# A change to a kernel

A Trainium2 kernel in Tile for eight cores. Each change is traced through the code before it is run; then its result is given, and at the end why.

## The inputs

From the reference program:

~~~python
D_MODEL = 1024
BATCH = 1
SEQ = 128
DEPTH = 2
DEC_BATCH = 1
DEC_SEQ = 512
PAST_LEN = 128
GRID_W = 64
CONV_W = 512
N_HEADS = 8
HEAD_DIM = 64
ATTN_W = N_HEADS * HEAD_DIM
POOL_W = 512
POOL_SIZES = (2, 4, 8, 16)
POOL_GROUP = POOL_W // len(POOL_SIZES)
N_BRANCH = 3
BRANCH_W = 512
WIN_H_MAX = 8
WIN_W = 16
Q_BLK_W = 16
K_BAND_W = Q_BLK_W + WIN_W
CTX_Q_BLOCK = 128
D_FF = 2816
CONV_K = 3
EPS = 1e-6
IN_W = 3 * CONV_W + 3 * ATTN_W + POOL_W + N_BRANCH * D_MODEL
kernel_name = "hybrid_diffusion_prefix_trunk_step"
F32 = jnp.float32
_drawn_inputs = setup_float32
def setup_float32(seed: int = 0) -> dict:
    key = jax.random.key(0)
    ks = jax.random.split(key, 24)
    nrm = jax.random.normal
    D = D_MODEL
    return {
        "x_prompt": nrm(ks[0], (BATCH, SEQ, D), F32),
        "x_sample": nrm(ks[1], (DEC_BATCH, DEC_SEQ, D), F32),
        "cache_kv": nrm(ks[2], (DEC_BATCH, DEPTH, 2, N_HEADS, PAST_LEN, HEAD_DIM), F32),
        "c": nrm(ks[3], (DEC_BATCH, D), F32),
        "c_ctx": nrm(ks[4], (D,), F32),
        "w_mod": nrm(ks[5], (DEPTH, D, 6 * D), F32) * (0.5 * D ** -0.5),
        "b_mod": nrm(ks[6], (DEPTH, 6 * D), F32) * 0.02,
        "g_norm1": 1.0 + 0.02 * nrm(ks[7], (DEPTH, D), F32),
        "g_norm2": 1.0 + 0.02 * nrm(ks[8], (DEPTH, D), F32),
        "w_in": nrm(ks[9], (DEPTH, D, IN_W), F32) * D ** -0.5,
        "conv_w": nrm(ks[10], (DEPTH, CONV_K, CONV_W), F32) * CONV_K ** -0.5,
        "rpb": nrm(ks[11], (DEPTH, N_HEADS, 2 * WIN_H_MAX - 1, 2 * WIN_W - 1), F32) * 0.1,
        "pool_w": nrm(ks[12], (DEPTH, len(POOL_SIZES), POOL_GROUP, POOL_GROUP), F32) * POOL_GROUP ** -0.5,
        "pool_scale": 1.0 + 0.02 * nrm(ks[13], (DEPTH, POOL_W), F32),
        "w_branch": nrm(ks[14], (DEPTH, N_BRANCH, BRANCH_W, D), F32) * BRANCH_W ** -0.5,
        "w_out": nrm(ks[15], (DEPTH, D, D), F32) * D ** -0.5,
        "ffn_w_up": nrm(ks[16], (DEPTH, D, 2 * D_FF), F32) * D ** -0.5,
        "ffn_conv": nrm(ks[17], (DEPTH, CONV_K, D_FF), F32) * CONV_K ** -0.5,
        "ffn_w_down": nrm(ks[18], (DEPTH, D_FF, D), F32) * D_FF ** -0.5,
        "g_final": 1.0 + 0.02 * nrm(ks[19], (D,), F32),
    }
def setup_float32(seed=0):
    import zlib
    import numpy as np
    out = dict(_drawn_inputs(seed))
    spreads = {}
    factors = {'cache_kv': 3.418,
     'g_norm1': 2.813,
     'g_norm2': 6.731,
     'rpb': 23.856,
     'pool_scale': 8.0,
     'g_final': 8.174}
    for name, (base, spread) in spreads.items():
        noise = np.random.default_rng([zlib.crc32(name.encode()), seed]).standard_normal(out[name].shape)
        drawn = base * np.exp(spread * noise) if base else spread * noise
        out[name] = __import__('jax').numpy.asarray(drawn.astype(out[name].dtype))
    for name, factor in factors.items():
        out[name] = (out[name] * factor).astype(out[name].dtype)
    return out
def setup_inputs():
    return {k: jnp.asarray(v).astype(jnp.bfloat16) for k, v in setup_float32(0).items()}
~~~

## The kernel

This version passes the check below. Parts that the changes do not touch are left out, as marked.

~~~python
import numpy as np
import ml_dtypes
import concourse.bass as bass
from concourse import mybir
ALL = ("core_a", "core_b", "hbm")
F32 = mybir.dt.float32
BF = mybir.dt.bfloat16
ACT = mybir.ActivationFunctionType
ALU = mybir.AluOpType
AX = mybir.AxisListType
G8 = [list(range(8))]
D = 1024
# ... lines 13 to 54 left out
def kernel(tc, ins, outs):
    import contextlib
    nc = tc.nc
    V, A, T = nc.vector, nc.scalar, nc.tensor
# ... lines 59 to 62 left out
    flip_tab = nc.inline_tensor(np.ascontiguousarray(np.eye(128, dtype=np.float32)[::-1]).astype(ml_dtypes.bfloat16), name="fliptab")
    rpb_pad = nc.dram_tensor("rpb_pad", [1024], BF)
    es = contextlib.ExitStack()
    with es:
        cp = es.enter_context(tc.sbuf_pool(name="const", bufs=1))
        wp = es.enter_context(tc.sbuf_pool(name="work", bufs=2))
        w1 = es.enter_context(tc.sbuf_pool(name="work1", bufs=1))
# ... lines 70 to 73 left out
        def psum_mm():
            return pmm.tile([128, 512], F32, name="mm")
        def psum_at():
            return pat.tile([128, 512], F32, name="at")
        def mm(out, lhsT, rhs, start, stop):
            return T.matmul(out, lhsT=lhsT, rhs=rhs, start=start, stop=stop, skip_group_check=True)
        AG = "R p f -> S p R f"
# ... lines 81 to 85 left out
        def exch(items, stream):
            with tc.collective(replica_groups=G8, shared_outs=[d for d, _, _ in items], sems=len(items), stream=stream) as cc:
                for k, (d, s, pat_) in enumerate(items):
                    sz = {"sizes": {"p": 16}} if "(p g)" in pat_ else {}
                    n = cc.remote_dma_broadcast_einops(d, s, remote_sem=cc.sems[k], repeat=pat_, **sz)
                    chain(nc.cur_bb.bb.instructions[-1])
                    cc.wait_inc(cc.sems[k], n, acquire=[d])
        def reduce_scatter(dst, src, stream):
            with tc.collective(replica_groups=G8, shared_outs=[dst], shared_ins=[src], sems=1, stream=stream) as cc:
                n = cc.remote_dma_broadcast_einops(dst, src, remote_sem=cc.sems[0], reduce="R p S f -> S p f", op=ALU.add)
# ... lines 96 to 98 left out
        def load(out, in_, depth=3, after=None):
# ... lines 100 to 108 left out
        A.dma_start(out=cR[0:1, :], in_=ins["c"][:, :])
        A.dma_start(out=cR[1:2, :], in_=ins["c_ctx"].rearrange("(o d) -> o d", o=1))
        ident = cp.tile([128, 128], BF, name="ident")
        A.dma_start(out=ident[:], in_=ident_tab[:, :])
        B2 = cp.tile([96, 128], BF, name="B2")
        A.dma_start(out=B2[:], in_=ins["b_mod"].rearrange("l (j d) -> (l j) d", d=128))
        R = cp.tile([64, 128], BF, name="R")
        V.memset(R[:], 0.0)
        A.dma_start(out=R[0:8, :], in_=ins["g_norm1"][0].rearrange("(k p) -> k p", p=128))
# ... lines 118 to 120 left out
        for q in range(2):
            load_wmod(0, q, depth=4)
        S, P = Stream(), Stream()
        xn = xp.tile([128, 5, 1024], BF, name="xall", offset=0)
        for t in range(4):
            load(xn[:, t, :], ins["x_sample"][0, t * 128:(t + 1) * 128, :], depth=4)
        load(xn[:, 4, :], ins["x_prompt"][0], depth=4)
        pid = nc.sync.partition_id()
        flip = cp.tile([128, 128], BF, name="flip")
# ... lines 130 to 132 left out
        def load_small():
            nc.sync.dma_start(out=R[9:11, :], in_=ins["g_norm2"][:, :])
            nc.sync.dma_start(out=R[11:12, :], in_=ins["g_final"].rearrange("(o d) -> o d", o=1))
            fc = ins["ffn_conv"].rearrange("l t d -> (l t) d")
            for m in range(3):
                w = 128 if m < 2 else 96
                nc.sync.dma_start(out=R[12 + 6 * m:18 + 6 * m, :w], in_=fc[:, m * 128:m * 128 + w])
# ... lines 140 to 146 stand in the diff
            st.h = cp.tile([128, 8, n], BF, name="h" + nm)
            st.u = [cp.tile([128, n + 2], BF, name="u%d" % m + nm) for m in range(3)]
            for t in st.u:
                nc.gpsimd.memset(t[:, 0:1], 0.0)
                nc.gpsimd.memset(t[:, n + 1:n + 2], 0.0)
            st.hm = cp.tile([64, n + 2], BF, name="hm" + nm)
            nc.gpsimd.memset(st.hm[:, 0:1], 0.0)
            nc.gpsimd.memset(st.hm[:, n + 1:n + 2], 0.0)
        wmf = wmod[0][:].rearrange("p j d -> p (j d)")
        xgs = [{k: wmf[:, o_:o_ + 8 * w_].rearrange("p (r f) -> p r f", r=8) for k, o_, w_ in (("A", 0, 256), ("B", 2048, 256), ("P", 4096, 128))},
               {k: cp.tile([128, 8, w_], BF, name="xg" + k)[:] for k, w_ in (("A", 258), ("B", 254), ("P", 128))}]
        ones = cp.tile([128, 128], BF, name="ones")
        V.memset(ones[:], 1.0)
        win, wbr, wout, wup, wdn, wp2, wb2, ckv, wbp, E, bmt = [], [], [], [], [], [], [], [], [], [], []
        for l in range(2):
            win.append(cp.tile([128, 8, 832], BF, name="win%d" % l))
            wbr.append(cp.tile([128, 2, 4, 128], BF, name="wbr%d" % l))
            wout.append(cp.tile([128, 8, 128], BF, name="wout%d" % l))
            wup.append(cp.tile([128, 8, 2, 352], BF, name="wup%d" % l))
            wdn.append(cp.tile([128, 3, 1024], BF, name="wdn%d" % l))
            wp2.append(wp2[0] if l else w1.tile([128, 4, 128], BF, name="wp2"))
            wb2.append(wb2[0] if l else w1.tile([128, 4, 128], BF, name="wb2"))
            ckv.append(cp.tile([128, 2, 64], BF, name="ckv%d" % l))
            wbp.append(cp.tile([128, 8, 128], BF, name="wbp%d" % l))
            E.append(cp.tile([128, 8, 48], BF, name="E%d" % l))
            bmt.append([cp.tile([128, 8, 32], BF, name="bm%d%d" % (l, v)) for v in range(3)])
        def load_win(l, secs, **kw):
            wi = ins["w_in"][l].rearrange("(k p) c -> p k c", p=128)
            for s in secs:
                if s < 7:
                    off = {0: 256, 3: 320, 1: 0, 4: 64, 2: 128, 5: 192, 6: 384}[s]
                    load(win[l][:, :, off:off + 64], wi[:, :, bass.ds(pid * 64 + s * 512, 64)], **kw)
                else:
                    b = s - 7
                    load(win[l][:, :, 448 + b * 128:576 + b * 128], wi[:, :, bass.ds(pid * 128 + 3584 + b * 1024, 128)], **kw)
                kw.pop("after", None)
# ... lines 183 to 190 left out
        def load_out(l, **kw):
            load(wout[l][:], ins["w_out"][l].rearrange("(k p) c -> p k c", p=128), **kw)
# ... lines 193 to 198 left out
        def load_dn(l, **kw):
            wd = ins["ffn_w_down"][l]
            for m in range(3):
                w = 128 if m < 2 else 96
                load(wdn[l][:w, m, :], wd[m * 128:m * 128 + w, :], **kw)
# ... lines 204 to 210 stand in the diff
            base = 32 + l * 465
# ... lines 212 to 224 stand in the diff
        load(xo[:, 0:4, :], ins["x_sample"][0, :, bass.ds(pid * 128, 128)].rearrange("(t p) d -> p t d", p=128))
        load(xo[:, 4, :], ins["x_prompt"][0, :, bass.ds(pid * 128, 128)])
        load_branch(0)
        load_out(0)
        pc = psum_at()
        pcb = pc[:].bitcast(BF)
        T.transpose(pcb[:, 0:2], cR[:, :], ident[0:2, 0:2])
# ... lines 232 to 235 left out
        V.tensor_scalar(cth[:], cth[:], 1.0, 0.5, ALU.add, ALU.mult)
# ... lines 237 to 240 left out
        msum, mod, av, gtv, shb, mg8 = [], [], [], [], [], []
        for l in range(2):
            msum.append(cp.tile([128, 6, 8, 2], F32, name="msum%d" % l))
            mod.append(cp.tile([128, 6, 2], F32, name="mod%d" % l))
            av.append(cp.tile([128, 2, 2], F32, name="av%d" % l))
            gtv.append(cp.tile([128, 2], F32, name="gtv%d" % l))
            shb.append(cp.tile([128, 2, 8, 2], BF, name="shb%d" % l))
            mg8.append(mg8[0] if l else [cp.tile([128, 8, 32], F32, name="mg8a"), cp.tile([128, 8, 64], F32, name="mg8b")])
        pidv = nc.vector.partition_id()
        def mods_send(l, q):
            ps = psum_at()
            lo, hi = (0, 16) if q == 0 else (16, 48)
            for jk in range(lo, hi):
                mm(ps[:, 2 * (jk - lo):2 * (jk - lo) + 2], wmod[l][:, jk, :], cT[:], True, True)
            w = 2 * (hi - lo)
            mp = w1.tile([128, w], F32, name="mp%d" % q)
            V.tensor_copy(mp[:], ps[:, 0:w])
            exch([(mg8[l][q][:], mp[:], AG)], "M")
        def mods_recv(l, q):
            lo, hi = (0, 16) if q == 0 else (16, 48)
            ms = msum[l][:].rearrange("p j k s -> p (j k s)")[:, 2 * lo:2 * hi]
            V.tensor_reduce(ms, mg8[l][q][:].rearrange("p r c -> p c r"), axis=AX.X, op=ALU.add)
            mj = msum[l][:].rearrange("p j k s -> p (j k) s")[:, lo:hi, :]
            V.tensor_tensor(mj, mj, bT[:, 48 * l + lo:48 * l + hi].unsqueeze(2).broadcast_to([128, hi - lo, 2]), ALU.add)
        def mods_own(l):
            V.tensor_copy(mod[l][:].unsqueeze(2), msum[l][:, :, bass.ds(pidv, 1), :])
            for i in range(2):
                g = C[:, G1O:G1O + 1] if i == 0 else C[:, G2O + l:G2O + l + 1]
                if (l, i) != (0, 0):
                    V.tensor_scalar(av[l][:, i, :], mod[l][:, 1 + 3 * i, :], 1.0, g, ALU.add, ALU.mult)
                    V.tensor_copy(shb[l][:, i, :, :], msum[l][:, 3 * i, :, :])
            V.tensor_scalar(gtv[l][:], mod[l][:, 2, :], 0.5, None, ALU.mult)
        bias = [[cp.tile([128, 6, 2], F32, name="bias%d%d" % (l, i)) for i in range(2)] for l in range(2)]
# ... lines 274 to 276 left out
        def make_bias(l, i):
# ... lines 278 to 292 left out
            else:
                pv = ps[:, 0:12].rearrange("p (h t s) -> p h t s", h=2, t=3)
# ... lines 295 to 297 left out
        def make_pool_w(l):
# ... lines 299 to 335 left out
        def norm_x(st, key, lo, hi, a):
            n = hi - lo
            x = st.x[:, lo:hi]
            A.activation(sqb[key][:, :n], x, ACT.Square)
            xa = w1.tile([128, 258], BF, name="xa" + key)
            V.tensor_scalar(xa[:, :n], x, a, None, ALU.mult)
            return xa
        def norm_send(q_, key, n, xa):
            nb = (n + 127) // 128
            ps = psum_at()
            for q in range(nb):
                mm(ps[:, q:q + 1], sqb[key][:, 128 * q:128 * q + 128], ones[:, 0:1], True, True)
            row = w1.tile([128, 3], F32, name="row" + key)
            V.tensor_copy(row[:, :nb], ps[:, 0:nb])
            exch([(sss[q_][key][:, :, 0:nb], row[:, 0:nb], AG), (xgs[q_][key][:, :, :n], xa[:, :n], AG)], key)
        def norm_stats(q_, key, n):
            nb = (n + 127) // 128
            tot = wp.tile([128, 3], F32, name="ntot")
            V.tensor_reduce(tot[:, :nb], sss[q_][key][:, :, 0:nb].rearrange("p r q -> p q r"), axis=AX.X, op=ALU.add)
            y = newton_rsqrt(tot[:, :nb], nb, 1.0 / D)
            dgs = w1.tile([128, NB[key], 128], BF, name="dgs" + key)
            for q in range(nb):
                w = min(128, n - 128 * q)
                V.tensor_scalar(dgs[:, q, :w], ident[:, :w], y[:, q:q + 1], None, ALU.mult)
            return dgs
        def norm_apply(q_, st, key, lo, hi, dgs):
# ... lines 362 to 370 left out
        def gemm(ps, lhs, rhs, ks=8):
            for k in range(ks):
                r = mm(ps, lhs(k), rhs(k), k == 0, k == ks - 1)
            return r
        def sm_head(ps, ncols):
            nmx = wp.tile([128, 1], F32, name="nmx")
            V.tensor_reduce(nmx[:], ps[:, :ncols], axis=AX.X, op=ALU.max, negate=True)
            pr = wp.tile([128, 384], BF, name="pr")
            sm = wp.tile([128, 1], F32, name="smx")
            A.activation(pr[:, :ncols], ps[:, :ncols], ACT.Exp, bias=nmx[:], accum_out=sm[:])
            return pr, sm
        def sm_norm(sm):
            rc = wp.tile([128, 1], F32, name="rc")
            V.reciprocal(rc[:], sm[:])
            dg = wp.tile([128, 128], BF, name="dg")
            V.tensor_scalar(dg[:], ident[:], rc[:], None, ALU.mult)
            return dg
        def sm_tr(pr, dg, ncols):
            pp = psum_at()
            for t in range(ncols // 128):
                mm(pp[:, t * 128:(t + 1) * 128], pr[:, t * 128:(t + 1) * 128], dg[:], True, True)
            pT = wp.tile([128, 384], BF, name="pT")
            A.copy(pT[:, :ncols], pp[:, :ncols])
            return pT
        def win_sec(st, l, ps, s, lo, hi, p0=0):
            return gemm(ps[:, p0 + lo:p0 + hi], lambda k: win[l][:, k, s * 128:s * 128 + 128], lambda k: st.h[:, k, lo:hi])
        def region(st, nm, shape, off):
            return xp.tile(shape, BF, name=nm, offset=off)
        def conv_y(st, l, pbq, q0):
# ... lines 400 to 403 left out
            cv = w1.tile([64, n], BF, name="cv" + nm)
# ... lines 405 to 408 left out
        def pool_pz(st, l, ps, c0):
            for t in range(st.nt):
                for k in range(8):
                    mm(ps[:, c0 + t * 64:c0 + (t + 1) * 64], st.h[:, k, t * 128:(t + 1) * 128], win[l][:, k, 384:448], k == 0, k == 7)
        def pool_band(st, pzs):
            n = st.n
            pd = psum_mm()
            tb = 0 if st.i == 0 else 4
            for t in range(st.nt):
                lo, hi = max(0, 128 * t - 8), min(n, 128 * t + 136)
                mm(pd[0:64, lo:hi], pzs[:, t, :], btab[:, tb + t, 0:hi - lo], t == 0, t == st.nt - 1)
            pl = w1.tile([128, n // 2], BF, name="pl" + st.nm)
            for hf in range(2):
                A.copy(pl[64 * hf:64 * hf + 64, :], pd[0:64, hf * (n // 2):(hf + 1) * (n // 2)])
            return pl
        def pool_proj(st, l, plg, outs_):
            for r in range(8):
                for hf in range(2):
                    mm(outs_[hf], wbp[l][64 * hf:64 * hf + 64, r, :], plg[64 * hf:64 * hf + 64, r, :], r == 0, r == 7)
        HALF = "R (p g) f -> S (R p) g f"
        def gates(st, l, b_):
            n, i, nm = st.n, st.i, st.nm
# ... lines 431 to 458 stand in the diff
                load_dn(1)
            vb = w1.tile([128, 4, 8, 32], BF, name="vb")
            pa_ = phv[64:128, :]
            for j0 in range(2):
# ... lines 463 to 487 stand in the diff
                sc = psum_at()
                mm(sc[:, 0:256], flip[:], bmt[l][v][:].rearrange("p a b -> p (a b)"), True, False)
                ql = qT[64:128, 128 * j:128 * j + 128]
                kr = ck[64:128, :].rearrange("p (r c) -> p r c", c=64)[:, :, kb:kb + 32]
# ... lines 492 to 589 stand in the diff
            V.tensor_tensor(m1[:], t2[:], t0[:], ALU.add)
            p1 = psum_mm()
            for q in range(2):
                for a in range(4):
                    mm(p1[:].rearrange("p (r c) -> p r c", r=8)[:, :, 32 * q:32 * q + 32], wbr[l][:, 1, a, :],
                       S.atg[q][:, a, :].rearrange("p (r c) -> p r c", r=8), a == 0, a == 3)
            t1 = w1.tile([128, 512], BF, name="gt1S")
            m2 = w1.tile([128, 512], BF, name="m2S")
            mgs = []
            for q, s_ in enumerate((slice(0, 258), slice(258, 512))):
                w_ = s_.stop - s_.start
                V.scalar_tensor_tensor(t1[:, s_], S.g[1][:, s_], 1.0, p1[:, s_], ALU.add, ALU.mult)
                V.tensor_tensor(m2[:, s_], m1[:, s_], t1[:, s_], ALU.add)
# ... lines 603 to 608 stand in the diff
            for o in copsP:
                o()
            cgP = region(P, "cgP", [128, 4, 128], 22592)
            plgP = region(P, "plgP", [128, 8, 64], 23616)
            atgP = region(P, "atgP", [128, 4, 128], 24640)
            exch([(plgP[:], plP[:], AG), (atgP[:], atP[:], HALF), (cgP[:], cvP[:], HALF)], "P")
            for b_ in range(3):
# ... lines 616 to 636 stand in the diff
            ts = []
            for b_ in (2, 1, 0):
                t = w1.tile([128, 128], BF, name="gt%dP" % b_)
                if b_ < 2:
                    V.scalar_tensor_tensor(t[:], P.g[b_][:], 1.0, pq[:, b_ * 128:(b_ + 1) * 128], ALU.add, ALU.mult)
                else:
                    V.scalar_tensor_tensor(t[:, 0:64], P.g[b_][:, 0:64], 1.0, pq[:, 256:320], ALU.add, ALU.mult)
                    V.scalar_tensor_tensor(t[:, 64:128], P.g[b_][:, 64:128], 1.0, pq2[:, 320:384], ALU.add, ALU.mult)
                ts.append(t)
            m1P = w1.tile([128, 128], BF, name="m1P")
            V.tensor_tensor(m1P[:], ts[0][:], ts[1][:], ALU.add)
            m2P = w1.tile([128, 128], BF, name="m2P")
# ... lines 649 to 663 stand in the diff
            st, ulo, uhi, lo, hi = CH[key]
            n, i, b = hi - lo, st.i, bias[l][1]
            acts = []
            for m in range(3):
                w = 128 if m < 2 else 96
                pu = psum_mm()
                r = gemm(pu[:w, :uhi - ulo], lambda k: wup[l][:, k, 0, m * 128:m * 128 + w], lambda k: st.h[:, k, ulo:uhi])
                u = st.u[m]
                A.activation(u[:w, 1 + ulo:1 + uhi], pu[:w, :uhi - ulo], ACT.Identity, bias=b[:w, m, i:i + 1])
                pv = psum_mm()
                gemm(pv[:w, :n], lambda k: wup[l][:, k, 1, m * 128:m * 128 + w], lambda k: st.h[:, k, lo:hi])
                cw = lambda t: C[0:w, FCV + 6 * m + 3 * l + t:FCV + 1 + 6 * m + 3 * l + t]
                t0 = wp.tile([128, 258], BF, name="t0")
                V.tensor_scalar(t0[:w, :n], u[:w, lo:hi], cw(0), None, ALU.mult)
                V.scalar_tensor_tensor(t0[:w, :n], u[:w, lo + 1:hi + 1], cw(1), t0[:w, :n], ALU.mult, ALU.add)
                V.scalar_tensor_tensor(t0[:w, :n], u[:w, lo + 2:hi + 2], cw(2), t0[:w, :n], ALU.mult, ALU.add)
                ge = wp.tile([128, 258], BF, name="ge")
                A.activation(ge[:w, :n], t0[:w, :n], ACT.Gelu_apprx_tanh)
                ac = w1.tile([128, 256], BF, name="ac%d%s" % (m, key))
                V.scalar_tensor_tensor(ac[:w, :n], pv[:w, :n], b[:w, 3 + m, i:i + 1], ge[:w, :n], ALU.add, ALU.mult)
                acts.append(ac)
                if m == 0:
                    first[key] = r
# ... lines 687 to 709 stand in the diff
        def ffn_res(l, key):
            st, _, _, lo, hi = CH[key]
            if key != "B":
                st.x2 = w1.tile([128, st.n], F32, name="x2" + st.nm)
            V.scalar_tensor_tensor(st.x2[:, lo:hi], st.dst[key][:], mod[l][:, 5, st.i:st.i + 1], st.x[:, lo:hi], ALU.mult, ALU.add)
        fin_pending = []
        def final_send(st, t, key):
            sl = slice(t * 128, (t + 1) * 128)
            xf = wp.tile([128, 128], BF, name="xf")
            V.tensor_scalar(xf[:], st.x2[:, sl], C[:, GFO:GFO + 1], None, ALU.mult)
            sq = wp.tile([128, 128], BF, name="sqf")
            A.activation(sq[:], st.x2[:, sl], ACT.Square)
            px = psum_at()
            mm(px[:, 256:257], sq[:], ones[:, 0:1], True, True)
            T.transpose(px[:].bitcast(BF)[:, 0:128], xf[:], ident[:])
# ... lines 725 to 745 left out
        ptb = pt[:].bitcast(BF)
# ... lines 747 to 764 left out
        def half_t(q, kp):
            px = psum_at() if kp % 2 else psum_mm()
            for kk in range(2):
                for t in range(2):
                    k = 2 * kp + kk
                    mm(px[:, kk * 256 + t * 128:kk * 256 + (t + 1) * 128], xn[:, 2 * q + t, k * 128:(k + 1) * 128], dg0[:, 2 * q + t, :], True, True)
            return px
        def half_e(q, kp, px, eng):
            for kk in range(2):
                k = 2 * kp + kk
                o_, i_ = S.h[:, k, 256 * q:256 * q + 256], px[:, kk * 256:kk * 256 + 256]
                if eng == "A":
                    A.activation(o_, i_, ACT.Identity, bias=sh(k, 0), scale=a0[:, k, 0:1])
                else:
                    V.tensor_scalar(o_, i_, a0[:, k, 0:1], sh(k, 0), ALU.mult, ALU.add)
# ... lines 780 to 784 left out
        mods_recv(0, 0)
        V.scalar_tensor_tensor(a0[:], msum[0][:, 1, :, :], 1.0, C[:, G1F:G1F + 8].unsqueeze(2).broadcast_to([128, 8, 2]), ALU.add, ALU.mult)
        pA = [half_t(0, kp) for kp in range(4)]
        for kp in range(4):
# ... lines 789 to 798 stand in the diff
                px = psum_at()
                for kk in range(4):
                    k = 4 * hf + kk
                    mm(px[:, kk * 128:(kk + 1) * 128], xn[:, 4, k * 128:(k + 1) * 128], dg0[:, 4, :], True, True)
                for kk in range(4):
                    k = 4 * hf + kk
                    if hf:
                        A.activation(P.h[:, k, :], px[:, kk * 128:(kk + 1) * 128], ACT.Identity, bias=sh(k, 1), scale=a0[:, k, 1:2])
                    else:
                        V.tensor_scalar(P.h[:, k, :], px[:, kk * 128:(kk + 1) * 128], a0[:, k, 1:2], sh(k, 1), ALU.mult, ALU.add)
        def late_consts():
            pt2 = psum_at()
# ... lines 811 to 817 stand in the diff
            for st, t0_ in ((S, 0), (P, 4)):
                px = psum_at()
                pxb = px[:].bitcast(BF)
                for t in range(st.nt):
# ... lines 822 to 850 stand in the diff
                    load_win(1, (1, 4, 2, 5, 0, 3, 6, 7, 8, 9), depth=2)
# ... lines 852 to 862 stand in the diff
            if l == 0:
# ... lines 864 to 878 stand in the diff
                ffn_res(0, "B")
# ... lines 880 to 896 stand in the diff
                final_send(S, 2, "B0")
                final_send(S, 3, "B1")
                final_recv()
                ffn_res(1, "P")
                final_send(P, 0, "P0")
                for _ in range(3):
                    final_recv()
~~~

## The check

Each version is built for the chip and then run in the instruction-level simulator with its race detector on. The run must end, and the outputs must be finite and agree with the reference within bounds. A version can fail by a data race, a semaphore race, a deadlock, NaN or inf, wrong values, a read of memory that it has not written, or a refusal by the build. The simulator fills memory that was never written with NaN and refuses most reads of bytes that still belong to an earlier tile. Tile gives a tile its slot at its first write; tiles of one tag take their slots in the order in which the code first writes them, while other ready work may be reordered; a deadlock over slots is found when the kernel is built. The race detector takes semaphore waits and drains, with what follows from them, as order. Queue order serves between TensorE's matmuls and transposes, except in the row-tile case below; on another engine it does not order a compute instruction's write after an earlier compute instruction's read, whatever the distance. It also counts as data races, when nothing orders them, two engines on one PSUM bank and 32-partition quadrant, reads included; two matmuls from different row tiles of one tiling mode into one bank and quadrant; and two Pool instructions in which different Q7 cores both read or both write the same 16 partitions, the cores being counted from each operand's start partition. A wait on an engine's compute instruction covers its earlier compute instructions. Most reads of SBUF or PSUM bytes last written under another tensor's name are refused, padding included.

## Change 1, to the kernel above

~~~diff
--- before.py
+++ after.py
@@ -140,7 +140,6 @@
             nc.sync.dma_start(out=R[30:38, :], in_=ins["pool_scale"].rearrange("l (g e) -> (l g) e", g=4))
             nc.sync.dma_start(out=R[38:44, :64], in_=ins["conv_w"].rearrange("l t d -> (l t) d"))
             nc.sync.dma_start(out=R[8:9, :], in_=ins["g_norm1"][1:2, bass.ds(pid * 128, 128)])
-            nc.sync.dma_start(out=flip[:], in_=flip_tab[:, :])
         G1F, G1O, G2O, GFO, FCV, PSC, CVW = 0, 8, 9, 11, 12, 30, 38
         for st, n, i, nm in ((S, 512, 0, "S"), (P, 128, 1, "P")):
             st.n, st.i, st.nm, st.nt = n, i, nm, n // 128
@@ -204,7 +203,7 @@
                 kw.pop("after", None)
         load_win(0, (1, 4, 2, 5, 0, 3), depth=4)
         nc.sync.dma_start(out=rpb_pad[:].rearrange("(o f) -> o f", o=1), in_=rp1[:])
-        load_win(0, (6,), depth=4)
+        load_win(0, (6, 9), depth=4)
         mtab = cp.tile([128, 3, 32], BF, name="mtab")
         nc.sync.dma_start(out=mtab[:].rearrange("p a b -> p (a b)"), in_=mask_tab[:, :])
         def load_E(l):
@@ -212,13 +211,15 @@
             for r in range(8):
                 src = bass.AP(rpb_pad, base + r * 31 - 16, [[1, 16], [31, 8], [1, 48]])
                 nc.sync.dma_start(out=E[l][16 * r:16 * r + 16, :, :], in_=src)
+        nc.sync.dma_start(out=flip[:], in_=flip_tab[:, :])
         load_E(0)
         btab = cp.tile([128, 5, 144], BF, name="btab")
         pidh = nc.sync.snap(pid // 2)
         load(btab[:].rearrange("p a b -> p (a b)"), pool_tab[bass.ds(pidh, 1), :, :].rearrange("o p f -> (o p) f"))
         load_ckv(0)
-        load_win(0, (9, 7, 8), depth=4)
+        load_win(0, (7,), depth=4)
         load_small()
+        load_win(0, (8,), depth=4)
         for q in range(2, 6):
             load_wmod(0, q, depth=4)
         xo = win[1][:].rearrange("p k c -> p (k c)")[:, 0:640].rearrange("p (t d) -> p t d", t=5)
@@ -431,28 +432,48 @@
             pg = psum_mm()
             g = w1.tile([128, n], BF, name="g%d" % b_ + nm)
             st.g[b_] = g
-            def piece(ks):
+            def piece(ks, lo=0, hi=n):
                 for k in ks:
-                    mm(pg[:, :n], win[l][:, k, 448 + b_ * 128:576 + b_ * 128], st.h[:, k, :], k == 0, k == 7)
+                    mm(pg[:, lo:hi], win[l][:, k, 448 + b_ * 128:576 + b_ * 128], st.h[:, k, lo:hi], k == 0, k == 7)
             def fin():
                 A.activation(g[:], pg[:, :n], ACT.Tanh, bias=hb[l][:, b_, i:i + 1], scale=0.5)
             return piece, fin
-        def mixer(l, norm_b, norm_p, mid):
+        def mixer(l, norm_b, norm_p, hooks):
+            run = lambda k: hooks.get(k, lambda: None)()
             b = bias[l][0]
-            pck, phv, pbq = psum_mm(), psum_mm(), psum_mm()
+            S.g, P.g = [None] * 3, [None] * 3
+            pck, pbq, phv = psum_mm(), psum_mm(), psum_mm()
             cb = 256
             win_sec(S, l, pck, 0, 0, cb)
+            if l == 0:
+                norm_b[0]()
+            win_sec(S, l, pbq, 2, 0, cb)
             win_sec(S, l, phv, 1, 0, cb)
-            win_sec(S, l, pbq, 2, 0, cb)
-            norm_b()
+            if l == 0:
+                norm_b[1]()
+            else:
+                norm_b()
+            ga, fa = gates(S, l, 2)
+            if l == 1:
+                ga(range(8), 0, cb)
             r = win_sec(S, l, pck, 0, cb, 512)
+            ck = w1.tile([128, 512], BF, name="ckS")
+            A.activation(ck[:], pck[:], ACT.Identity, bias=b[:, 0, 0:1])
             if l == 0:
                 load_up(0, after=r)
                 load_dn(0)
                 load_E(1)
                 make_biasmask(1)
-            ck = w1.tile([128, 512], BF, name="ckS")
-            A.activation(ck[:], pck[:], ACT.Identity, bias=b[:, 0, 0:1])
+                norm_p()
+            win_sec(S, l, pbq, 2, cb, 512)
+            qT = w1.tile([128, 512], BF, name="qTS")
+            V.tensor_scalar(qT[64:128, :].rearrange("p (j r q) -> p r j q", j=4, r=8),
+                            pbq[64:128, :].rearrange("p (r j q) -> p r j q", r=8, j=4), b[64:128, 2, 0:1], 0.125, ALU.add, ALU.mult)
+            ptv = psum_at()
+            pvb = ptv[:].bitcast(BF)
+            T.transpose(pvb[0:64, 512:640], ckv[l][:, 0, :], ident[:])
+            ktc = w1.tile([128, 128], BF, name="ktc")
+            V.tensor_copy(ktc[64:128, :], pvb[0:64, 512:640])
             r = win_sec(S, l, phv, 1, cb, 512)
             if l == 1:
                 load_up(1, after=r)
@@ -463,25 +484,6 @@
                 o_ = vb[64:128, j0::2, :, :]
                 i_ = bass.AP(pa_.tensor, pa_.offset + 8 * j0, [list(pa_.ap[0]), [24, 2], [64, 8], [1, 32]])
                 A.activation(o_, i_, ACT.Identity, bias=b[64:128, 1, 0:1])
-            win_sec(S, l, pbq, 2, cb, 512)
-            norm_p()
-            V.scalar_tensor_tensor(S.hm[:, 1:513], phv[0:64, :], b[0:64, 1, 0:1], ck[0:64, :], ALU.add, ALU.mult)
-            qT = w1.tile([128, 512], BF, name="qTS")
-            V.tensor_scalar(qT[64:128, :].rearrange("p (j r q) -> p r j q", j=4, r=8),
-                            pbq[64:128, :].rearrange("p (r j q) -> p r j q", r=8, j=4), b[64:128, 2, 0:1], 0.125, ALU.add, ALU.mult)
-            pz = psum_mm()
-            pool_pz(S, l, pz, 0)
-            pzs = w1.tile([128, 4, 64], BF, name="pzsS")
-            A.copy(pzs[:].rearrange("p t c -> p (t c)"), pz[:, :256])
-            ptv = psum_at()
-            pvb = ptv[:].bitcast(BF)
-            T.transpose(pvb[0:64, 512:640], ckv[l][:, 0, :], ident[:])
-            ktc = w1.tile([128, 128], BF, name="ktc")
-            for j in range(4):
-                for hf in range(2):
-                    vv = vb[64:128, j, 4 * hf:4 * hf + 4, :].rearrange("p r c -> p (r c)")
-                    T.transpose(pvb[:, (2 * j + hf) * 64:(2 * j + hf + 1) * 64], vv, ident[64:128, 64:128])
-            V.tensor_copy(ktc[64:128, :], pvb[0:64, 512:640])
             def score(j):
                 kb = min(max(16 * j - 8, 0), 32)
                 v = (0, 1, 1, 2)[j]
@@ -492,98 +494,85 @@
                 mm(sc[:, 0:256], ql, kr, False, False)
                 mm(sc[:, 256:384], ql, ktc[64:128, :], False, True)
                 return sc
-            po = [None]
+            po = [None, None]
             vn = w1.tile([128, 8, 64], BF, name="vnS")
             def pv(j, pT):
                 for t in range(3):
                     vt = vn[:, 2 * j + t, :] if t < 2 else ckv[l][:, 1, :]
-                    mm(po[0][64:128, j * 128:(j + 1) * 128], vt, pT[:, t * 128:(t + 1) * 128], t == 0, t == 2)
-            h0 = sm_head(score(0), 384)
-            h1 = sm_head(score(1), 384)
-            V.tensor_copy(vn[:].rearrange("p t c -> p (t c)"), pvb[:, 0:512])
+                    mm(po[j // 2][64:128, (j % 2) * 128:(j % 2) * 128 + 128], vt, pT[:, t * 128:(t + 1) * 128], t == 0, t == 2)
+            at = w1.tile([64, 512], BF, name="atS")
+            def at_out(q):
+                V.tensor_copy(at[:, q * 256:(q + 1) * 256].rearrange("p (r j q) -> p r j q", r=8, j=2),
+                              po[q][64:128, 0:256].rearrange("p (j r q) -> p r j q", j=2, r=8))
+                exch([(S.atg[q][:], at[:, q * 256:(q + 1) * 256], HALF)], "AB"[q])
             plg = region(S, "plgS", [128, 8, 256], 0)
             S.atg = [region(S, "atg%dS" % q, [128, 4, 256], 4096 + 2048 * q) for q in range(2)]
             cvg = region(S, "cvgS", [128, 4, 512], 8192)
-            cops, cv = conv_y(S, l, pbq, 0)
-            S.g, P.g = [None] * 3, [None] * 3
+            h0 = sm_head(score(0), 384)
+            h1 = sm_head(score(1), 384)
+            V.scalar_tensor_tensor(S.hm[:, 1:513], phv[0:64, :], b[0:64, 1, 0:1], ck[0:64, :], ALU.add, ALU.mult)
+            pz = psum_mm()
+            pool_pz(S, l, pz, 0)
             d0 = sm_norm(h0[1])
+            pzs = w1.tile([128, 4, 64], BF, name="pzsS")
+            A.copy(pzs[:].rearrange("p t c -> p (t c)"), pz[:, :256])
+            ptw = psum_mm()
+            pwb = ptw[:].bitcast(BF)
+            for j in range(4):
+                for hf in range(2):
+                    vv = vb[64:128, j, 4 * hf:4 * hf + 4, :].rearrange("p r c -> p (r c)")
+                    T.transpose(pwb[:, (2 * j + hf) * 64:(2 * j + hf + 1) * 64], vv, ident[64:128, 64:128])
             T0 = sm_tr(h0[0], d0, 384)
+            V.tensor_copy(vn[:].rearrange("p t c -> p (t c)"), pwb[:, 0:512])
+            h2 = sm_head(score(2), 384)
             pl = pool_band(S, pzs)
             exch([(plg[:], pl[:], AG)], "C")
-            ga, fa = gates(S, l, 2)
-            ga(range(0, 4))
+            d1 = sm_norm(h1[1])
+            if l == 0:
+                ga(range(0, 4))
+            else:
+                ga(range(0, 8), cb, 512)
+                norm_p()
             po[0] = psum_mm()
             pv(0, T0)
-            h2 = sm_head(score(2), 384)
+            T1 = sm_tr(h1[0], d1, 384)
+            cops, cv = conv_y(S, l, pbq, 0)
             cops[0]()
-            ga(range(4, 8))
-            d1 = sm_norm(h1[1])
-            T1 = sm_tr(h1[0], d1, 384)
+            h3 = sm_head(score(3), 384)
+            d2 = sm_norm(h2[1])
+            if l == 0:
+                ga(range(4, 8))
+            pv(1, T1)
+            at_out(0)
             fa()
+            T2 = sm_tr(h2[0], d2, 384)
             cops[1]()
             gb, fb = gates(S, l, 0)
             gb(range(0, 4))
-            pv(1, T1)
-            h3 = sm_head(score(3), 384)
+            d3 = sm_norm(h3[1])
+            po[1] = psum_mm()
+            pv(2, T2)
+            T3 = sm_tr(h3[0], d3, 384)
+            cops[2]()
             gb(range(4, 8))
-            at = w1.tile([64, 512], BF, name="atS")
-            def at_out(q):
-                V.tensor_copy(at[:, q * 256:(q + 1) * 256].rearrange("p (r j q) -> p r j q", r=8, j=2),
-                              po[0][64:128, q * 256:(q + 1) * 256].rearrange("p (j r q) -> p r j q", j=2, r=8))
-                exch([(S.atg[q][:], at[:, q * 256:(q + 1) * 256], HALF)], "AB"[q])
-            d2 = sm_norm(h2[1])
-            T2 = sm_tr(h2[0], d2, 384)
-            cops[2]()
-            pp_ = psum_mm()
-            for s in range(3):
-                win_sec(P, l, pp_, s, 0, 128, 128 * s)
+            fb()
+            pv(3, T3)
             cops[3]()
             exch([(cvg[:], cv[:], HALF)], "C")
-            at_out_done = False
-            pv(2, T2)
-            d3 = sm_norm(h3[1])
-            T3 = sm_tr(h3[0], d3, 384)
-            pool_pz(P, l, pp_, 384)
-            fb()
-            pv(3, T3)
-            at_out(0)
             at_out(1)
-            ckP = w1.tile([128, 128], BF, name="ckP")
-            A.activation(ckP[:], pp_[:, 0:128], ACT.Identity, bias=b[:, 0, 1:2])
-            pzsP = w1.tile([128, 1, 64], BF, name="pzsP")
-            A.copy(pzsP[:].rearrange("p t c -> p (t c)"), pp_[:, 384:448])
-            qTP = w1.tile([128, 128], BF, name="qTP")
-            V.tensor_scalar(qTP[64:128, :], pp_[64:128, 256:384], b[64:128, 2, 1:2], 0.125, ALU.add, ALU.mult)
-            vT = w1.tile([128, 128], BF, name="vTP")
-            V.tensor_scalar(vT[64:128, :], pp_[64:128, 128:256], b[64:128, 1, 1:2], None, ALU.add)
-            V.scalar_tensor_tensor(P.hm[:, 1:129], pp_[0:64, 128:256], b[0:64, 1, 1:2], ckP[0:64, :], ALU.add, ALU.mult)
             gc, fc_ = gates(S, l, 1)
             gc(range(0, 8))
-            scP = psum_at()
-            mm(scP[:, 0:128], qTP[64:128, :], ckP[64:128, :], True, True)
-            hP = sm_head(scP, 128)
-            ptp = psum_at()
-            ptb = ptp[:].bitcast(BF)
-            T.transpose(ptb[:, 0:64], ckP[64:128, :], ident[64:128, 64:128])
-            T.transpose(ptb[:, 64:128], vT[64:128, :], ident[64:128, 64:128])
-            kv = w1.tile([128, 2, 64], BF, name="kvP")
-            V.tensor_copy(kv[:].rearrange("p t c -> p (t c)"), ptb[:, 0:128])
-            P.kv = kv
-            plP = pool_band(P, pzsP)
-            mid()
+            fc_()
+            make_pool_w(l)
+            run("own")
             p2 = [psum_mm(), psum_mm()]
             pool_proj(S, l, plg, [p[:, :256] for p in p2])
-            fc_()
-            dP = sm_norm(hP[1])
-            TP = sm_tr(hP[0], dP, 128)
             t2 = w1.tile([128, 512], BF, name="gt2S")
             for hf in range(2):
                 V.scalar_tensor_tensor(t2[:, 256 * hf:256 * hf + 256], S.g[2][:, 256 * hf:256 * hf + 256], 1.0, p2[hf][:, :256], ALU.add, ALU.mult)
             p0 = psum_mm()
             for a in range(4):
                 mm(p0[:], wbr[l][:, 0, a, :], cvg[:, a, :], a == 0, a == 3)
-            poP = psum_at()
-            mm(poP[64:128, 0:128], kv[:, 1, :], TP[:, 0:128], True, True)
             t0 = w1.tile([128, 512], BF, name="gt0S")
             V.scalar_tensor_tensor(t0[:], S.g[0][:], 1.0, p0[:], ALU.add, ALU.mult)
             m1 = w1.tile([128, 512], BF, name="m1S")
@@ -603,6 +592,47 @@
                 mg = region(S, "mg%dS" % q, [128, 8, w_], 12288 + 4128 * q)
                 exch([(mg[:], m2[:, s_], AG)], "AB"[q])
                 mgs.append(mg)
+            pp_ = psum_mm()
+            for s in range(3):
+                win_sec(P, l, pp_, s, 0, 128, 128 * s)
+            pool_pz(P, l, pp_, 384)
+            ckP = w1.tile([128, 128], BF, name="ckP")
+            A.activation(ckP[:], pp_[:, 0:128], ACT.Identity, bias=b[:, 0, 1:2])
+            pzsP = w1.tile([128, 1, 64], BF, name="pzsP")
+            A.copy(pzsP[:].rearrange("p t c -> p (t c)"), pp_[:, 384:448])
+            qTP = w1.tile([128, 128], BF, name="qTP")
+            V.tensor_scalar(qTP[64:128, :], pp_[64:128, 256:384], b[64:128, 2, 1:2], 0.125, ALU.add, ALU.mult)
+            vT = w1.tile([128, 128], BF, name="vTP")
+            V.tensor_scalar(vT[64:128, :], pp_[64:128, 128:256], b[64:128, 1, 1:2], None, ALU.add)
+            V.scalar_tensor_tensor(P.hm[:, 1:129], pp_[0:64, 128:256], b[0:64, 1, 1:2], ckP[0:64, :], ALU.add, ALU.mult)
+            plP = pool_band(P, pzsP)
+            scP = psum_at()
+            mm(scP[:, 0:128], qTP[64:128, :], ckP[64:128, :], True, True)
+            hP = sm_head(scP, 128)
+            ptp = psum_at()
+            ptb = ptp[:].bitcast(BF)
+            T.transpose(ptb[:, 0:64], ckP[64:128, :], ident[64:128, 64:128])
+            T.transpose(ptb[:, 64:128], vT[64:128, :], ident[64:128, 64:128])
+            kv = w1.tile([128, 2, 64], BF, name="kvP")
+            V.tensor_copy(kv[:].rearrange("p t c -> p (t c)"), ptb[:, 0:128])
+            P.kv = kv
+            dP = sm_norm(hP[1])
+            x1 = w1.tile([128, 512], F32, name="x1S")
+            pm, pm2 = psum_mm(), psum_mm()
+            xold = S.x
+            S.x = x1
+            gemm(pm[:, 0:258], lambda k: wout[l][:, k, :], lambda k: mgs[0][:, k, :])
+            V.scalar_tensor_tensor(x1[:, 0:258], pm[:, 0:258], gtv[l][:, 0:1], xold[:, 0:258], ALU.mult, ALU.add)
+            xaA = norm_x(S, "A", 0, 258, av[l][:, 1, 0:1])
+            gemm(pm2[:, 0:254], lambda k: wout[l][:, k, :], lambda k: mgs[1][:, k, :])
+            norm_send(1, "A", 258, xaA)
+            V.scalar_tensor_tensor(x1[:, 258:512], pm2[:, 0:254], gtv[l][:, 0:1], xold[:, 258:512], ALU.mult, ALU.add)
+            xaB = norm_x(S, "B", 258, 512, av[l][:, 1, 0:1])
+            norm_send(1, "B", 254, xaB)
+            make_bias(l, 1)
+            TP = sm_tr(hP[0], dP, 128)
+            poP = psum_at()
+            mm(poP[64:128, 0:128], kv[:, 1, :], TP[:, 0:128], True, True)
             atP = w1.tile([64, 128], BF, name="atP")
             V.tensor_copy(atP[:], poP[64:128, 0:128])
             copsP, cvP = conv_y(P, l, pp_, 256)
@@ -616,21 +646,12 @@
                 g_, f_ = gates(P, l, b_)
                 g_(range(8))
                 f_()
-            make_bias(l, 1)
-            x1 = w1.tile([128, 512], F32, name="x1S")
-            pm, pm2 = psum_mm(), psum_mm()
-            xold = S.x
-            S.x = x1
-            gemm(pm[:, 0:258], lambda k: wout[l][:, k, :], lambda k: mgs[0][:, k, :])
-            V.scalar_tensor_tensor(x1[:, 0:258], pm[:, 0:258], gtv[l][:, 0:1], xold[:, 0:258], ALU.mult, ALU.add)
-            xaA = norm_x(S, "A", 0, 258, av[l][:, 1, 0:1])
-            gemm(pm2[:, 0:254], lambda k: wout[l][:, k, :], lambda k: mgs[1][:, k, :])
-            norm_send(1, "A", 258, xaA)
-            V.scalar_tensor_tensor(x1[:, 258:512], pm2[:, 0:254], gtv[l][:, 0:1], xold[:, 258:512], ALU.mult, ALU.add)
-            xaB = norm_x(S, "B", 258, 512, av[l][:, 1, 0:1])
+            def p_branch():
+                p_branch_(l, plgP, atgP, cgP)
+            return p_branch
+        def p_branch_(l, plgP, atgP, cgP):
             pq, pq2 = psum_mm(), psum_mm()
             pool_proj(P, l, plgP, [pq[:, 256:320], pq2[:, 320:384]])
-            norm_send(1, "B", 254, xaB)
             for b_, src_ in ((1, atgP), (0, cgP)):
                 for a in range(4):
                     mm(pq[:, b_ * 128:(b_ + 1) * 128], wbr[l][:, b_, a, :], src_[:, a, :], a == 0, a == 3)
@@ -649,15 +670,16 @@
             V.tensor_tensor(m2P[:], m1P[:], ts[2][:], ALU.add)
             mgP = region(P, "mgP", [128, 8, 128], 20544)
             exch([(mgP[:], m2P[:], AG)], "P")
-            def p_out():
-                pmP = psum_at()
-                gemm(pmP[:, 0:128], lambda k: wout[l][:, k, :], lambda k: mgP[:, k, :])
-                x1P = w1.tile([128, 128], F32, name="x1P")
-                V.scalar_tensor_tensor(x1P[:], pmP[:, 0:128], gtv[l][:, 1:2], P.x[:], ALU.mult, ALU.add)
-                P.x = x1P
-                xaP = norm_x(P, "P", 0, 128, av[l][:, 1, 1:2])
-                norm_send(1, "P", 128, xaP)
-            return p_out
+            P.mg = mgP
+        def p_out(l):
+            mgP = P.mg
+            pmP = psum_at()
+            gemm(pmP[:, 0:128], lambda k: wout[l][:, k, :], lambda k: mgP[:, k, :])
+            x1P = w1.tile([128, 128], F32, name="x1P")
+            V.scalar_tensor_tensor(x1P[:], pmP[:, 0:128], gtv[l][:, 1:2], P.x[:], ALU.mult, ALU.add)
+            P.x = x1P
+            xaP = norm_x(P, "P", 0, 128, av[l][:, 1, 1:2])
+            norm_send(1, "P", 128, xaP)
         CH = {"A": (S, 0, 258, 0, 256), "B": (S, 258, 512, 256, 512), "P": (P, 0, 128, 0, 128)}
         first = {}
         def ffn_up(l, key, hooks={}):
@@ -687,23 +709,34 @@
                 if m in hooks:
                     hooks[m]()
             return acts
-        def ffn_down(l, key, acts):
+        def ffn_down(l, key, acts, pre=None, post=None):
             st, _, _, lo, hi = CH[key]
             n = hi - lo
             per = 512 // n
             dsrc = region(st, "dsrc" + key, [128, 8, n], {"A": 0, "B": 4096, "P": 8192}[key])
+            pds = []
+            def evac(g):
+                o_ = dsrc[:, g * per:(g + 1) * per, :].rearrange("p s f -> p (s f)")
+                if g % 2:
+                    V.tensor_copy(o_, pds[g][:])
+                else:
+                    A.copy(o_, pds[g][:])
             for g in range(8 // per):
                 pd = psum_mm()
+                pds.append(pd)
                 for q in range(per):
                     s_ = g * per + q
                     for m in range(3):
                         w = 128 if m < 2 else 96
                         mm(pd[:, q * n:(q + 1) * n], wdn[l][0:w, m, s_ * 128:(s_ + 1) * 128], acts[m][:w, :n], m == 0, m == 2)
-                o_ = dsrc[:, g * per:(g + 1) * per, :].rearrange("p s f -> p (s f)")
-                if g % 2:
-                    V.tensor_copy(o_, pd[:])
-                else:
-                    A.copy(o_, pd[:])
+                if pre is None:
+                    evac(g)
+                elif g == 2:
+                    evac(0)
+                    pre()
+            if pre is not None:
+                for g in range(1, 8 // per):
+                    evac(g)
             st.dst = getattr(st, "dst", {})
             st.dst[key] = w1.tile([128, n], BF, name="ddst" + key)
             reduce_scatter(st.dst[key][:], dsrc[:], "R" + key)
@@ -789,10 +822,15 @@
             half_e(0, kp, pA[kp], "AAAV"[kp])
         rows(2, 4)
         sq_v(4)
-        def start_b():
-            pB = [half_t(1, kp) for kp in range(4)]
-            for kp in range(4):
-                half_e(1, kp, pB[kp], "VAVA"[kp])
+        pB = []
+        def start_b0():
+            pB.extend(half_t(1, kp) for kp in range(2))
+            half_e(1, 0, pB[0], "V")
+            half_e(1, 1, pB[1], "A")
+        def start_b1():
+            pB.extend(half_t(1, kp) for kp in range(2, 4))
+            half_e(1, 2, pB[2], "V")
+            half_e(1, 3, pB[3], "A")
             rows(4, 5)
         def start_p():
             for hf in range(2):
@@ -811,7 +849,6 @@
             ptb2 = pt2[:].bitcast(BF)
             T.transpose(ptb2[:, 0:64], R[:, :], ident[0:64, 0:64])
             V.tensor_copy(C[:], ptb2[:, 0:64])
-            mods_send(0, 1)
         make_biasmask(0)
         kvgs = [cp.tile([128, 8, 128], BF, name="kvg%d" % l) for l in range(2)]
         def own_x():
@@ -822,29 +859,29 @@
                     T.transpose(pxb[:, t * 128:(t + 1) * 128], xo[:, t0_ + t, :], ident[:])
                 st.x = w1.tile([128, st.n], F32, name="x2" + st.nm)
                 V.tensor_copy(st.x[:], pxb[:, :st.n])
-        def bmid():
-            own_x()
-            make_pool_w(0)
-            mods_recv(0, 1)
-            mods_own(0)
         def npp0():
             start_p()
             late_consts()
+        def own0():
+            own_x()
+            mods_send(0, 1)
         hold = {}
         for l in range(2):
             if l == 0:
-                p_out = mixer(0, start_b, npp0, bmid)
+                p_branch = mixer(0, (start_b0, start_b1), npp0, {"own": own0})
+                mods_recv(0, 1)
+                mods_own(0)
             else:
                 norm_apply(0, S, "A", 0, 256, hold["A"])
                 def nb():
                     norm_apply(0, S, "B", 256, 512, norm_stats(0, "B", 256))
                 def npp():
                     norm_apply(0, P, "P", 0, 128, norm_stats(0, "P", 128))
-                p_out = mixer(1, nb, npp, lambda: None)
+                p_branch = mixer(1, nb, npp, {})
             norm_apply(1, S, "A", 0, 258, norm_stats(1, "A", 258))
             hold["B"] = norm_stats(1, "B", 254)
-            def hk0():
-                p_out()
+            def hkA0():
+                norm_apply(1, S, "B", 258, 512, hold["B"])
                 if l == 0:
                     for q in range(6):
                         load_wmod(1, q, depth=2, after=first["A"] if q == 0 else None)
@@ -852,11 +889,13 @@
                     load_ckv(1)
                     load_branch(1)
                     load_out(1)
-            ga_ = ffn_up(l, "A", {0: hk0, 1: lambda: norm_apply(1, S, "B", 258, 512, hold["B"])})
-            exch([(kvgs[l][:], P.kv[:].rearrange("p v d -> p (v d)"), AG)], "M")
-            def hkB0():
-                hold["P"] = norm_stats(1, "P", 128)
-            gb_ = ffn_up(l, "B", {0: hkB0, 2: lambda: norm_apply(1, P, "P", 0, 128, hold["P"])})
+            def hkA2():
+                p_branch()
+                exch([(kvgs[l][:], P.kv[:].rearrange("p v d -> p (v d)"), AG)], "M")
+            ga_ = ffn_up(l, "A", {0: hkA0, 2: hkA2})
+            def hkB2():
+                p_out(l)
+            gb_ = ffn_up(l, "B", {2: hkB2})
             for v in range(2):
                 nc.sync.dma_start(out=outs[2][0, l, v].rearrange("h p d -> p h d"),
                                   in_=kvgs[l][:].rearrange("p h (v d) -> p h v d", v=2)[:, :, v, :])
@@ -864,15 +903,17 @@
                 mods_send(1, 0)
                 mods_send(1, 1)
             ffn_down(l, "A", ga_)
+            norm_apply(1, P, "P", 0, 128, norm_stats(1, "P", 128))
             if l == 0:
                 gp_ = ffn_up(l, "P", {1: lambda: (mods_recv(1, 0), mods_recv(1, 1), mods_own(1))})
-                ffn_res(0, "A")
-                xs = S.x
-                S.x = S.x2
-                xaA = norm_x(S, "A", 0, 256, av[1][:, 0, 0:1])
-                S.x = xs
-                norm_send(0, "A", 256, xaA)
-                ffn_down(0, "B", gb_)
+                def preA():
+                    ffn_res(0, "A")
+                    xs = S.x
+                    S.x = S.x2
+                    xaA = norm_x(S, "A", 0, 256, av[1][:, 0, 0:1])
+                    S.x = xs
+                    norm_send(0, "A", 256, xaA)
+                ffn_down(0, "B", gb_, preA)
                 ffn_down(0, "P", gp_)
                 make_bias(1, 0)
                 hold["A"] = norm_stats(0, "A", 256)
@@ -880,17 +921,17 @@
                 S.x = S.x2
                 xaB = norm_x(S, "B", 256, 512, av[1][:, 0, 0:1])
                 norm_send(0, "B", 256, xaB)
-                make_pool_w(1)
                 ffn_res(0, "P")
                 P.x = P.x2
                 xaP = norm_x(P, "P", 0, 128, av[1][:, 0, 1:2])
                 norm_send(0, "P", 128, xaP)
             else:
                 gp_ = ffn_up(l, "P")
-                ffn_res(1, "A")
-                final_send(S, 0, "A0")
-                final_send(S, 1, "A1")
-                ffn_down(1, "B", gb_)
+                def preA():
+                    ffn_res(1, "A")
+                    final_send(S, 0, "A0")
+                    final_send(S, 1, "A1")
+                ffn_down(1, "B", gb_, preA)
                 ffn_down(1, "P", gp_)
                 final_recv()
                 ffn_res(1, "B")
~~~

### Trace

1. The hunks in order, without judgement.
 - 140 and 212: the `flip` load moves from `load_small` to just before `load_E(0)`.
 - 204 and 212: the order of `load_win(0, ...)` becomes (6, 9), then (7,), then `load_small`, then (8,).
 - 431: `piece(ks, lo, hi)` works on column ranges of `pg`. The mixer takes `hooks`, and PSUM tiles are written in the order `pck`, `pbq`, `phv`. `norm_b` is split for layer 0 and `norm_p` moves earlier.
 - 463 to 492: the V transposes go to a new bank `ptw`, and `po` becomes two tiles with columns (j % 2)*128. `mid()` is replaced by `run("own")`.
 - 603: the prompt projections, `wout` for S, `norm_x`, `norm_send` A and B and `make_bias(l, 1)` move.
 - 616, 649: `p_branch_` and `p_out` become separate functions, with `P.mg` as carrier.
 - 687: `ffn_down` gets `pre`, with delayed evacuation through `pds`.
 - 789: `start_b` is split. 811: `mods_send(0, 1)` leaves `late_consts`.
 - 822 to 880: `bmid` is removed and `own0` added. `mods_recv(0, 1)` and `mods_own(0)` follow the mixer call, and the hooks and `preA` change.

2. `flip` and the window loads. Is `flip` written before its first read? The DMA into `flip[:]` stands before `load_E(0)`, and the first printed read is in `score(0)`, inside the mixer. The sections loaded are 1, 4, 2, 5, 0, 3, then 6, 9, 7, 8: all ten, each once. They are issued before `mixer(0, ...)`. Closed.

3. Column ranges in `gates`. In layer 1, `ga(range(8), 0, cb)` writes columns 0 to 255 with `start` at k = 0 and `stop` at k = 7. Later `ga(range(0, 8), cb, 512)` starts again in the same bank. By the Trainium skill's PSUM page, the second `first_mm` clears the bits of the whole bank and leaves the data alone. The first half has already finished accumulating, so its sums stay, and `fa()` reads all 512 columns after both. In layer 0 the calls are k = 0..3 and 4..7 over all columns: one group. The default `hi=n` binds that call's `n`. Closed.

4. PSUM slots in the opening. Does the new order need more `psum_mm` tiles at once than before? Before, `pck`, `phv`, `pbq` and the kp = 0 and 2 tiles of `start_b` were live together: five. Now `start_b0` has one mm tile (kp = 0) beside `pck` and `pbq`, and `start_b1` one (kp = 2) beside three. Later `pbq`, `pd`, the gate tile and `po[0]` make four, since `pz` ends at `pzs` and `ptw` at `vn`. At `po[1]` the live ones are `pbq`, gate 0 and `po[1]`, with `po[0]` released by `at_out(0)`. The peak does not pass five. Closed.

5. `po` columns. For j = 0, 1, 2, 3 the tile is 0, 0, 1, 1 and the columns 0, 128, 0, 128. `at_out(q)` reads `po[q][64:128, 0:256]` after pv(1) for q = 0 and after pv(3) for q = 1. The indices agree.

6. `ffn_down` with `pre`. For key "B", n = 256, per = 2, so g runs 0..3. After g = 2 the code calls `evac(0)` and `pre()`, g = 3 follows, then `evac(1)`, `evac(2)`, `evac(3)`. All four parts of `dsrc` are written before `reduce_scatter`, with at most three tiles live after `evac(0)`. Closed.

7. The modulation values of layer 0. The removed `bmid` held `own_x()`, `make_pool_w(0)`, `mods_recv(0, 1)` and `mods_own(0)`, and ran as `mid()` in the middle of the mixer. The new hook is `own0`: `own_x()` and `mods_send(0, 1)`. `make_pool_w(l)` is now in the mixer itself. The other two calls stand here:
 `p_branch = mixer(0, (start_b0, start_b1), npp0, {"own": own0})`
 `mods_recv(0, 1)`
 `mods_own(0)`
 They are traced after the whole mixer has returned.

8. What inside `mixer(0, ...)` needs them? The moved block has `V.scalar_tensor_tensor(x1[:, 0:258], pm[:, 0:258], gtv[l][:, 0:1], xold[:, 0:258], ...)`, followed by `norm_x(S, "A", 0, 258, av[l][:, 1, 0:1])` and `make_bias(l, 1)`. It stands at the mixer's own indentation, after the `mgs` loop and before `return p_branch`, so it runs during the call. This block was in the mixer before the change too, but then `mid()` preceded it.

9. Who writes `gtv[0]`? The line is `V.tensor_scalar(gtv[l][:], mod[l][:, 2, :], 0.5, None, ALU.mult)` in `mods_own`, and `av[l][:, 1, :]` is written there as well. Could another hook call it earlier? `hooks` holds only "own", `run` substitutes a no-op for any other key, and `own0` does not call `mods_own`. `norm_b` and `norm_p` are `start_b0`, `start_b1` and `npp0`, and none of them calls it.

10. Could a left-out line supply the value early? The j = 2 modulation is in q = 1, as `lo, hi = (16, 48)` against (0, 16) for q = 0. Its exchange `mods_send(0, 1)` now leaves only from `own0`, and its sum into `msum[0]` is made by `mods_recv(0, 1)`, which is traced after the mixer. So no valid `mod[0][:, 2, :]` can exist when the first read is traced. Automatic dependencies follow the traced order: the later write would be held behind this read, not the reverse.

11. In numbers: at the first `x1` operation in layer 0, `gtv[0]`, [128, 2] fp32 in the const pool, has had no write, and column 0 is taken as a scalar operand. `av[0][:, 1, 0:1]` and `shb[0]`, the layer-0 modulation input of `make_bias(0, 1)`, are in the same state. In layer 1 `mods_own(1)` runs in the hook of `ffn_up(0, "P")`, ahead of `mixer(1, ...)`, so only layer 0 is hit.

12. The remaining places. `preA` in layer 0 reads `av[1]` after the `gp_` hook has run `mods_own(1)`. `p_out` reads `P.mg`, set in hook 2 of A before hook 2 of B. `hold["P"]` is no longer used. `norm_apply(1, P, ...)` follows `p_out` and precedes `ffn_up(l, "P")`. No fault found here.

13. Forecast. Steps 7 to 11 give a read before the first write that follows from the code's order on every schedule; nothing else found comes before it. The expected failure is a read of never-written memory at the `gtv[0]` operand, with NaN in `x1` as the consequence if that read were let through. A refusal of the unplaced tile by the build is the nearest other form.

Verdict before the run: it reads memory that it has not written, or goes out of bounds (chance of passing: 3 in 100).

### Result

The version read memory that it had not written, or went out of bounds.

~~~text
concourse.bass_interp.WorkerFailure: Worker process crashed during simulation: 2 (exit code 1), 3 (exit code 1), 4 (exit code 1), 5 (exit code 1), 6 (exit code 1), 7 (exit code 1)
Worker 2 raised RuntimeError: Attempt to read data for sbuf tensor gtv0_252 (id: 62) accessed memory that's uninitialized
(The other workers' errors are in this exception's `raised`, and on stderr.)
~~~

## Trying a fix

Step 11 found this fault. The run shows it on worker 2: `gtv0_252` (id: 62) is `gtv[0]`, read by the first `x1` operation inside `mixer(0, ...)`. `mods_recv(0, 1)` and `mods_own(0)` must be traced after `own0` and before that operation.

~~~diff
--- before.py
+++ after.py
@@ -618,4 +618,5 @@
             P.kv = kv
             dP = sm_norm(hP[1])
+            run("mods")
             x1 = w1.tile([128, 512], F32, name="x1S")
             pm, pm2 = psum_mm(), psum_mm()
@@ -869,7 +870,5 @@
         for l in range(2):
             if l == 0:
-                p_branch = mixer(0, (start_b0, start_b1), npp0, {"own": own0})
-                mods_recv(0, 1)
-                mods_own(0)
+                p_branch = mixer(0, (start_b0, start_b1), npp0, {"own": own0, "mods": lambda: (mods_recv(0, 1), mods_own(0))})
             else:
                 norm_apply(0, S, "A", 0, 256, hold["A"])
~~~

The new hook follows `mods_send(0, 1)` in `own0` and precedes every printed read of `gtv[0]`, `av[0][:, 1, :]` and the inputs of `make_bias(0, 1)`. It takes no PSUM tile and no new slot, and layer 1 gets a no-op. The first fault stopped the run in layer 0, so a race or stale value further on could still be hidden; the build over slots has already passed. Chance of passing: 80 in 100.

The patched version passed the check.

The pass confirms that `mods_recv(0, 1)` and `mods_own(0)`, traced at the new hook, feed the layer-0 readers; the patched version was not run on a chip. The patch cures the fault and keeps the change's new order. It gives up only the late place of the two calls, after the mixer. The pass does not prove the other hunks one by one. No other printed place needs mending.

## Why change 1 failed

Tile derives dependencies from the order in which the code issues accesses, so a write issued after a read cannot feed it. Before the change, `mid()` protected these lines: it ran `bmid`, with `mods_recv(0, 1)` and `mods_own(0)`, earlier in the mixer.

A chip would be harmed too (not run): the code would scale by whatever bytes lie in `gtv[0]` and `av[0]`, giving wrong results.

The trace in hindsight. The forecast was right; steps 8 to 11 decided it. Step 3 holds. Step 4's "five" before the change recounts correctly: `pck`, `phv`, `pbq` and the tiles of kp = 0 and 2. Two side remarks of the trace are false, and neither touches the verdict. Step 1's "`norm_p` moves earlier" holds only for layer 0; in layer 1 the call now comes after `d1 = sm_norm(h1[1])`, later than before. Step 4's "beside `pck` and `pbq`" is false for `start_b0`: `pbq` has its first write only after `norm_b[0]()`, so of these two only `pck` holds a slot there, and the bound of five stands. Step 13's doubt whether the build would refuse the tile is settled: simulation was reached. Step 4 rests on pool sizes in left-out lines; the pass of the patched version, which keeps those hunks, settles it for the build, where a deadlock over slots is found, and for the simulator.

To carry over. When a change moves a setup call from inside a function to after its return, look inside that function for every reader of what the call writes, and check that a write is still issued before the first read.
